# A change to a kernel

A Trainium2 kernel in raw Bass. Each change is traced through the code before it is run; then its result is given, and at the end why.

## The inputs

From the reference program:

~~~python
D_MODEL = 1024
BATCH = 1
SEQ = 512
DEPTH = 2
N_MIXERS = 2
S5_GROUP = 16
S5_GROUPS = D_MODEL // S5_GROUP
S5_STATE = 64
N_HEADS = 16
HEAD_DIM = D_MODEL // N_HEADS
IDX_HEADS = 8
IDX_DIM = 64
TOPK_MAX = 256
Q_BLOCK = 128
ROPE_THETA = 10000.0
D_FF = ((8 * D_MODEL // 3 + 255) // 256) * 256
N_S5 = (DEPTH + 1) // 2
N_DSA = DEPTH // 2
DSA_PROJ = 3 * D_MODEL + IDX_HEADS * IDX_DIM + IDX_DIM + IDX_HEADS
EPS = 1e-6
DEPTH_2 = 1
HEAD_DIM_2 = 64
MEM_LEN = 256
NORM_EPS = 1e-6
NEG = -1e30
SCALE = HEAD_DIM_2 ** -0.5
A_HEADS = 4
A_CONFIGS = ((128, 1), (512, 4), (2048, 16))
B_HEADS = 4
SB_BLOCK = 128
C_HEADS = 4
C_KV_HEADS = 2
C_WINDOW = 128
D_HEADS = 4
MOBA_BLOCK = 256
MOBA_TOPK = 3
MOBA_QCHUNK = 16
BAND_BLOCK = 128
REL_BUCKETS = 32
REL_MAX_DIST = 2048
A_BIAS_LO = 0
C_BIAS_LO = A_HEADS
D_BIAS_LO = A_HEADS + C_HEADS
REL_HEADS = A_HEADS + C_HEADS + D_HEADS
X_HEADS = 4
X_HEAD_DIM = 64
X_W = X_HEADS * X_HEAD_DIM
X_SCALE = X_HEAD_DIM ** -0.5
def setup_inputs(seed=0):
    out = dict(first_inputs(seed))
    for name, value in second_inputs(seed + 1).items():
        if name != "x":
            out[name + "_2"] = value
    return out
def setup_inputs(seed=0):
    import zlib
    import numpy as np
    out = dict(_drawn_inputs(seed))
    spreads = {}
    factors = {'s5_lambda_re': 8.0,
     'dsa_q_norm': 8.0,
     'dsa_k_norm': 8.0,
     'g_mix_2': 3.471,
     'g_group_2': 4.552,
     'sinks_2': 8.0,
     'g_cross_2': 8.0,
     'g_mem_2': 8.0,
     'g_mlp_2': 4.118,
     'g_final_2': 2.745}
    for name, (base, spread) in spreads.items():
        noise = np.random.default_rng([zlib.crc32(name.encode()), seed]).standard_normal(out[name].shape)
        drawn = base * np.exp(spread * noise) if base else spread * noise
        out[name] = jnp.asarray(drawn.astype(out[name].dtype))
    for name, factor in factors.items():
        out[name] = (out[name] * factor).astype(out[name].dtype)
    return out
~~~

## The kernel

This version passes the check below. Parts that the changes do not touch are left out, as marked.

~~~python
from contextlib import ExitStack
import numpy as np
import concourse.bass as bass
from concourse import mybir
F32 = mybir.dt.float32
F32R = mybir.dt.float32r
I32 = mybir.dt.int32
ALU = mybir.AluOpType
ACT = mybir.ActivationFunctionType
AX = mybir.AxisListType
P = 128
S = 512
D = 1024
TB = S // P
KT = D // P
# ... lines 16 to 20 left out
NC = S // CH
# ... lines 22 to 25 left out
HD = 64
NH = 16
NI = 8
TOPK = min(256, S // 4)
ROUNDS = TOPK // 8
DSA_W = 3 * D + NI * HD + HD + NI
# ... lines 32 to 39 left out
BIAS_W = S + P - 1
SLOT = 2048
GAINS = ["norm_mix0", "norm_mix1", "norm_ffn0", "norm_ffn1", "g_mix", "g_cross", "g_mem", "g_mlp", "g_group", "s5_d"]
def shape_constants():
# ... lines 44 to 47 left out
    ang = np.arange(S, dtype=f)[:, None] * inv[None, :]
# ... lines 49 to 81 left out
XO_SLOT = 112
# ... lines 83 to 85 left out
GLU_PANEL, FFN_PANEL, DSA_PANEL, WO_PANEL, VAB_PANEL = 0, [4, 16], 6, 14, 18
# ... lines 87 to 95 left out
def program(nc, w, out):
    with ExitStack() as ctx:
# ... lines 98 to 101 left out
        x_res = fixed("x_res", [P, TB, D])
        xT_hi = fixed("xT_hi", [P, KT, S], F32R)
        xT_lo = fixed("xT_lo", [P, KT, S], F32R)
        raw = fixed("raw", [P, 2, SLOT])
        w_hi = fixed("w_hi", [P, 2, SLOT], F32R)
        w_lo = fixed("w_lo", [P, 2, SLOT], F32R)
        arena = fixed("arena", [P, 2 * FT * S])
        spare = fixed("spare", [P, 3072])
        ident = fixed("ident", [P, P])
# ... lines 111 to 135 left out
        w_idx = fixed("w_idx", [P, TB, NI])
# ... lines 137 to 139 left out
        PS = ctx.enter_context(nc.psum_tensor("PS", [P, 8, 512], F32))
        KB = 1024
        region_at = {n: nc.lookup_mloc(t).addr for n, t in (
            ("arena", arena), ("spare", spare), ("x_hi", xT_hi), ("x_lo", xT_lo), ("w_hi", w_hi), ("w_lo", w_lo), ("raw", raw),
            ("x_res", x_res), ("rope", rope), ("rope_q", rope_q), ("rope_k", rope_k))}
        def place(name, where, at, shape, dt=F32):
            return nc.alloc_sbuf_tensor_at(name, shape, dt, offset=region_at[where] + at)
        u = place("u", "arena", 0, [NC, G, CH, GH])
        y = place("y", "arena", 0, [NC, NB, CH, P])
        xp = place("xp", "arena", 32 * KB, [NC, CH, D])
# ... lines 150 to 157 left out
        pw_r = place("pw_r", "spare", 0, [P, G, CH + 1])
        pw_i = place("pw_i", "spare", 2304, [P, G, CH + 1])
        pw_rs = place("pw_rs", "spare", 4608, [P, G, CH + 1])
        pw_is = place("pw_is", "spare", 6912, [P, G, CH + 1])
# ... lines 162 to 168 left out
        in_t = place("in_t", "w_hi", 0, [P, GB, 2, GP])
        taps = place("taps", "w_hi", 8 * KB, [P, GB, CH, GH])
        lag = place("lag", "w_hi", 12 * KB, [GH, GB, CH, GH])
        bar = place("bar", "w_lo", 0, [P, 2, G, GH])
        prod1 = place("prod1", "w_lo", 0, [P, G, NC // 4])
        prod2 = place("prod2", "w_lo", 4 * KB, [P, G, NC // 4])
        rot = place("rot", "rope_k", 0, [P, 3 * P + NC + GH])
        turns_i = place("turns_i", "w_lo", 0, [P, G // 2, NC], I32)
        turns = place("turns", "raw", 0, [P, G // 2, NC])
        v1 = place("v1", "w_lo", 0, [P, GB, NC])
        v2 = place("v2", "w_lo", 2 * KB, [P, GB, NC])
        glu_sg = place("glu_sg", "spare", 0, [P, 2, 256])
        glu_v = place("glu_v", "spare", 2 * KB, [P, 2, 256])
        z = place("z", "w_lo", 4 * KB, [P, GB, NC])
        cz = place("cz", "w_lo", 8 * KB, [P, GB, NC])
        sz = place("sz", "w_lo", 10 * KB, [P, GB, NC])
        states = place("states", "w_lo", 12 * KB, [P, GB, NC])
        skip = place("skip", "x_res", 0, [P, NB, GH])
        skip_v = place("skip_v", "x_res", 512, [P, NB])
        junk = place("junk", "arena", 16 * KB, [NC, D])
        g_row = place("g_row", "x_res", 8 * KB, [1, D])
        tmp_a = place("tmp_a", "x_res", 4 * KB, [P, GB, CH + 1, GH])
        taps_last = place("taps_last", "x_res", 4 * KB, [P, GB, CH, GH])
        FIRST_SLOTS = (GLU_SLOT + GLU_SLOTS, FFN_SLOT[0] + FT + 2 * len(FFN_DOWN), WO_SLOT + 4, HIN_SLOT)
        x_n = place("x_n", "arena", 0, [P, TB, D])
        x_out = place("x_out", "x_lo", 0, [P, TB, D])
        hT_hi = place("hT_hi", "arena", 0, [P, FT, S], F32R)
        hT_lo = place("hT_lo", "arena", FT * S * 4, [P, FT, S], F32R)
        gbuf = place("gbuf", "spare", 0, [P, 2, 2, 512])
        sq_junk = place("sq_junk", "spare", 8 * KB, [P, D])
        stage = place("stage", "arena", 0, [P, 2, TB, 512])
        qT = place("qT", "arena", 16 * KB, [P, KT, S])
        kT = place("kT", "arena", 32 * KB, [P, KT, S])
        v_dsa = place("v_dsa", "arena", 48 * KB, [P, TB, D])
        qiT = place("qiT", "arena", 64 * KB, [P, NI // 2, S])
        kiT = place("kiT", "arena", 72 * KB, [P, S])
# ... lines 205 to 210 stand in the diff
        BLK = [0, 0, 2 * P, 5 * P]
        score = place("score", "spare", 6 * KB, [P, 9 * P])
        ranked = place("ranked", "arena", 64 * KB, [P, 9 * P])
        chosen = place("chosen", "arena", 64 * KB + 36 * P, [P, 9 * P])
        equal = place("equal", "spare", 2 * KB, [P, 512])
        seen = place("seen", "spare", 4 * KB, [P, 512])
        probs = place("probs", "arena", 0, [P, 8, 512])
        probs_t = place("probs_t", "spare", 0, [P, 4, 512])
        taken = place("taken", "arena", 0, [P, 6, 512])
        stay = [place("stay0", "arena", 12 * KB, [P, 2, 512]), place("stay1", "spare", 8 * KB, [P, 2, 512])]
        o_stick = [place("o_stick0", "rope_k", 0, [P, S]), place("o_stick1", "arena", 86 * KB, [P, S])]
        squares = [place(f"squares{n}", where, at * KB, [P, S]) for n, (where, at) in enumerate((
            ("arena", 12), ("arena", 14), ("arena", 66), ("arena", 68), ("spare", 8), ("spare", 10), ("arena", 62), ("arena", 64)))]
        sum_rows = place("sum_rows", "spare", 0, [P, S])
        hqk = place("hqk", "arena", 16 * KB, [P, 16, S])
        v_ab = place("v_ab", "arena", 48 * KB, [P, TB, 512])
        v_cd = place("v_cd", "arena", 56 * KB, [P, TB, 384])
        bias = place("bias", "arena", 62 * KB, [P, NREL, S])
        basis = place("basis", "spare", 0, [BUCKETS + 3, BIAS_W])
        table = place("table", "spare", 3 * KB, [BUCKETS + 3, NREL])
        bias_v = place("bias_v", "spare", 4 * KB, [NREL, BIAS_W])
        bias_dram = nc.dram_tensor("bias_dram", (NREL, BIAS_W), F32, kind="Internal").ap()
        mem = place("mem", "w_hi", 0, [P, 2, D])
        mem_junk = place("mem_junk", "arena", 16 * KB, [P, D])
        mem_diag = place("mem_diag", "arena", 20 * KB, [P, 2, P])
        memT = place("memT", "w_lo", 8 * KB, [P, KT, MEM])
# ... lines 237 to 241 left out
        qxT = place("qxT", "arena", 66 * KB, [P, 2, S])
        g_last = place("g_last", "arena", 78 * KB, [P, D])
        w_raw = [sem("w_raw0"), sem("w_raw1")]
        w_rounded, w_split, w_used = sem("w_rounded"), sem("w_split"), sem("w_used")
        t_free, t_first = sem("t_free"), sem("t_first")
        n_free, n_ready = sem("n_free"), sem("n_ready")
# ... lines 248 to 338 left out
        HEAD_COLS = {"q0": 0, "q1": 512, "k0": D, "k1": D + 512, "v0": 2 * D, "v1": 2 * D + 512}
        def head_slot(name):
            return DSA_SLOT + 3 + 2 * HEADS.index(name)
        def head_panel(name):
            return DSA_PANEL + 2 + HEADS.index(name)
        def bank_freed(panel, tb):
            return TB + TB * panel + tb + 1
        @block.sync
        def _(sp):
# ... lines 348 to 365 left out
            def slot_free(g):
                sp.wait_ge(w_split, g - 1)
            def put(par, dst, src):
                sp.dma_start(dst, src).then_inc(w_raw[par], 16)
            def load_pair(par, a, b, n):
                v = raw[:, par, 0:KT * 2 * n].rearrange("p (k t n) -> p k t n", t=2, n=n)
                put(par, v[:, :, 0, :], a)
                put(par, v[:, :, 1, :], b)
            def load_rows(par, src, n):
                m = src.shape[1]
                v = raw[:, par, 0:m * n].rearrange("p (k n) -> p k n", n=n)
                put(par, v[:, 0:m // 2, :], src[:, 0:m // 2, :])
                put(par, v[:, m // 2:m, :], src[:, m // 2:m, :])
# ... lines 379 to 381 left out
            def glu_load(g, j, k):
                v = raw[:, g % 2, :].rearrange("p (k t n) -> p k t n", t=2, n=256)
                put(g % 2, v[:, :, 0, :], glu[:, k:k + 4, 256 * j:256 * j + 256])
                put(g % 2, v[:, :, 1, :], glu[:, k:k + 4, D + 256 * j:D + 256 * j + 256])
            for j in range(4):
                for k in range(0, KT, 4):
# ... lines 388 to 390 left out
                    if g == 0:
                        def table_copy(n):
                            side, gs = n // 2, slice(G // TABS * n, G // TABS * n + G // TABS)
                            of, to = slice(GP * side, GP * side + GP), slice(GP - GP * side, P - GP * side)
# ... lines 395 to 448 left out
            panel_loads(DSA_SLOT, w_in[:, :, 3 * D:3 * D + 512], 512)
            slot_free(DSA_SLOT + 2)
            load_rows((DSA_SLOT + 2) % 2, w_in[:, :, 3 * D + 512:DSA_W], DSA_W - 3 * D - 512)
# ... lines 452 to 503 left out
            load_rows(XO_SLOT % 2, tiles(w["w_xo_2"][0]), D)
            sp.dma_start(g_last[:, :], w["g_final_2"].rearrange("(a d) -> a d", a=1).broadcast_to([P, D])).then_inc(ld_last, 16)
# ... lines 506 to 525 left out
        def _(pool):
# ... lines 527 to 546 left out
            rsqrt(rstd[:, 32:34], ssq[:, 32:34], 2, 1.0 / D).then_inc(mem_rstd, 1)
            for half in range(2):
                rows = slice(CH // 2 * half, CH // 2 * half + CH // 2)
                pool.wait_ge(s5_sq, rows.stop)
                rsqrt(rstd[0:NC, rows], ssq[0:NC, rows], CH // 2, 1.0 / D, NC).then_inc(s5_rstd, 1)
            def split_rest(g, par):
                pool.wait_ge(w_rounded, g + 1)
                if isinstance(g, int) and g - 1 in FIRST_SLOTS:
                    pool.wait_ge(w_split, g)
                pool.tensor_tensor(w_lo[:, par, :], raw[:, par, :], f32(w_hi[:, par, :]), ALU.subtract).then_inc(w_split, 1)
# ... lines 557 to 583 left out
            def head_add(e):
                if e < TB:
                    pool.wait_ge(n_free, bank_freed(DSA_PANEL, e))
# ... lines 587 to 590 left out
            def key_rstd(n, panel, tb):
                if n < TB:
                    pool.wait_ge(n_free, bank_freed(panel, tb))
# ... lines 594 to 598 left out
            def query_rstd(tb):
                pool.wait_ge(n_free, bank_freed(head_panel("q1"), tb))
# ... lines 601 to 631 left out
            def invert_columns(units, u0):
                for e in range(len(units)):
                    c = slice(e % 8, e % 8 + 1)
# ... lines 635 to 664 left out
        def _(act):
            act.dma_start(ident[:, :], w["c_ident"]).then_inc(ld_const, 16)
# ... lines 667 to 688 left out
            act.activation(small[:, 1:3, :].rearrange("p a g -> p (a g)"), PS[:, 0, 0:2 * G], ACT.Copy).then_inc(s5_nat_sb, 1)
# ... lines 690 to 693 left out
            act.activation(b_n[:, :, :].rearrange("p g h -> p h g"),
                           PS[:, 1:3, :].rearrange("p b (h g) -> p (b h) g", g=G), ACT.Copy).then_inc(s5_nat_sb, 1)
            act.wait_ge(s5_nat, 3)
            act.activation(b_s[:, :, :].rearrange("p g h -> p h g"),
                           PS[:, 3:5, :].rearrange("p b (h g) -> p (b h) g", g=G), ACT.Copy).then_inc(s5_nat_sb, 1)
            act.wait_ge(gains_t, 1)
            act.activation(gains[:, :], PS[:, 0, 0:len(GAINS) * KT], ACT.Copy).then_inc(gains_sb, 1)
# ... lines 701 to 706 left out
            for m in range(2):
                act.activation(mem_diag[:, m, :], ident[:, :], ACT.Copy, scale=rstd[:, 32 + m:33 + m]).then_inc(mem_scale, 1)
            def mem_turned(i):
                act.wait_ge(mem_t, i + 1)
                for q in range(2):
                    k = 2 * i + q
                    ins = act.activation(memT[:, k, :], PS[:, 1 + i, MEM * q:MEM * q + MEM], ACT.Copy, scale=gains[:, 6 * KT + k:6 * KT + k + 1])
# ... lines 714 to 721 left out
            act.activation(b_s[:, 0:G // 2, :].rearrange("p g h -> p (g h)"), PS[:, 0, :], ACT.Copy)
            act.activation(b_s[:, G // 2:G, :].rearrange("p g h -> p (g h)"), PS[:, 7, :], ACT.Copy).then_inc(s5_bs, 1)
            square(4, 5)
            act.wait_ge(s5_nat, 4)
            act.activation(c_n[:, :, :].rearrange("p g h -> p (g h)"), PS[:, 5:7, :].rearrange("p b n -> p (b n)"), ACT.Copy).then_inc(s5_nat_sb, 1)
            act.wait_ge(s5_nat, 5)
            act.activation(c_s[:, :, :].rearrange("p g h -> p (g h)"), PS[:, 1:3, :].rearrange("p b n -> p (b n)"), ACT.Copy).then_inc(s5_nat_sb, 1)
            square(5, CH)
            def kv_copy(j):
                act.wait_ge(kv_done, j + 1)
                act.activation(kv_new[:, j, :], PS[:, 4 + 3 * j, :], ACT.Copy).then_inc(kv_sb, 1)
            act.wait_ge(s5_sq, CH)
            for s in range(CH):
# ... lines 735 to 737 left out
                act.activation(u[:, :, s, :], xp[:, s, :].rearrange("p (g h) -> p g h", h=GH), ACT.Copy,
# ... lines 739 to 743 left out
            def decay_out(b):
                if b >= 1:
                    act.wait_ge(s5_cz, b)
                act.activation(decay[:, :, 1:NC], r8[:, GB * b:GB * b + GB].unsqueeze(2).broadcast_to([P, GB, NC - 1]), ACT.Copy).then_inc(s5_dec, 1)
            def in_map_out(b):
# ... lines 749 to 751 left out
                act.activation(in_t[:, :, :, :], PS[:, 2:4, :].rearrange("p b (g r q) -> p (b g) r q", r=2, q=GP), ACT.Copy).then_inc(s5_int_sb, 1)
            def lag_out(b):
# ... lines 754 to 756 left out
                act.activation(lag[:, :, :, :].rearrange("p g t h -> p (g t h)"),
                               PS[0:GH, 0:2, :].rearrange("p b n -> p (b n)"), ACT.Copy).then_inc(s5_lag_sb, 1)
            def states_out(b):
# ... lines 760 to 762 left out
                act.activation(states[:, :, :].rearrange("p g c -> p (g c)"), PS[:, 5, :], ACT.Copy).then_inc(s5_x_sb, 1)
            def table(n):
                side, at = n // 2, G // TABS * (n % 2)
                rows, gs, of = slice(GP * side, GP * side + GP), slice(G // TABS * n, G // TABS * n + G // TABS), slice(at, at + G // TABS)
# ... lines 767 to 772 left out
            def round_slot(g, par, use):
                act.wait_ge(w_raw[par], use * 32)
                if not isinstance(g, int) or g >= 2:
                    act.wait_ge(w_used, g - 1)
                act.activation(w_hi[:, par, :], raw[:, par, :], ACT.Copy).then_inc(w_rounded, 1)
# ... lines 778 to 781 left out
            for q in range(8):
                act.wait_ge(s5_ut, q + 1)
                act.activation(uT[:, GB * q:GB * q + GB, :].rearrange("p g c -> p (g c)"), PS[:, TURN_BANKS[q], :], ACT.Copy).then_inc(s5_ut_sb, 1)
# ... lines 785 to 800 left out
            def turn_hi(j0, n, gain=None, width=S, dst=xT_hi, view=None, banks=4, k0=0, order=range(KT), at=0):
                for n_th in range(k0, n):
# ... lines 803 to 807 left out
                    act.activation(o, i, ACT.Copy, scale=1.0 if gain is None else gains[:, gain * KT + k:gain * KT + k + 1]).then_inc(x_hi_done, 1)
# ... lines 809 to 816 left out
            def norm_early(n, sem_x, value, cols=slice(0, 512)):
# ... lines 818 to 820 left out
            def square_row(n, tb, sem_x, value, cols=slice(512, D)):
                act.wait_ge(sem_x, value - (TB - 1 - tb))
                row_squares(2 * TB * n + TB + tb, tb, cols, tb)
            def right_row(n, tb):
                act.wait_ge(row_rstd, TB * n + tb + 1)
                act.activation(x_n[:, tb, 512:D], x_res[:, tb, 512:D], ACT.Copy, scale=rstd[:, tb:tb + 1]).then_inc(norm_right, 1)
            def norm_sq(n, sem_x, value, cols=slice(512, D)):
# ... lines 828 to 832 left out
            def half_hi(j0, gain, banks, i):
                act.wait_ge(turned, turns_until(j0) + i + 1)
                for q in range(2):
                    k, half = 2 * (i % 4) + q, slice(256 * (i // 4), 256 * (i // 4) + 256)
                    ins = act.activation(xT_hi[:, k, half], PS[:, banks[i], 256 * q:256 * q + 256], ACT.Copy,
# ... lines 838 to 858 left out
            def glu_gate(e):
                j, tb = divmod(e, TB)
                if tb < TB - 1:
                    act.wait_ge(n_ready, 3 * (GLU_PANEL + j) + tb + 1)
                else:
                    act.wait_ge(w_used, GLU_SLOT + 2 * j + 2)
                if e >= 2:
                    act.wait_ge(n_free, TB + e - 1)
# ... lines 867 to 872 left out
            norm_early(0, glu_done, 3 * TB, slice(0, 768))
            round_run(8, 1)
            last = (glu_done, 4 * TB, slice(768, D))
# ... lines 876 to 894 left out
            def ffn_act(layer):
# ... lines 896 to 906 left out
                norm_early(1 + 2 * layer, n_free, TB * (FFN_PANEL[layer] + 2))
                round_run(g0 + FT + 2 + m, m - 1)
                norm_halves(1 + 2 * layer, n_free, TB * (FFN_PANEL[layer] + 3), (2, 5)[layer] * KT, (1, 4)[layer],
                            (2 * PANEL_BANKS, FIRST_BANKS + LATE_BANKS)[layer], g0 + FT + 1 + 2 * m)
            ffn_act(0)
            def panel_wait(ni, tb, g_last_slot):
                if tb < TB - 1:
                    act.wait_ge(n_ready, 3 * ni + tb + 1)
                else:
                    act.wait_ge(w_used, g_last_slot + 1)
            def head_turned(pi, dst, at):
                for j in range(4):
                    act.wait_ge(head_t, 4 * pi + j + 1)
                    act.activation(dst[:, at + j, :], PS[:, j, :], ACT.Copy).then_inc(head_t_sb, 1)
            def head_square(name, tb):
                n = TB * ("q0", "q1", "k0", "k1").index(name) + tb
                if n >= 2:
                    prev = n - 2
                    act.wait_ge(n_free, bank_freed(head_panel(("q0", "q1", "k0", "k1")[prev // TB]), prev % TB))
                panel_wait(head_panel(name), tb, head_slot(name) + 1)
                act.activation(head_sq[:, n % 2, :], PS[:, 4 + tb, :], ACT.Square).then_inc(head_sq_done, 1)
            def key_scale(n):
                st = stage[:, (3 + n // TB) % 2, n % TB, :]
                if n < TB:
                    act.wait_ge(head_added, 3 * TB + n + 1)
                else:
                    act.wait_ge(n_free, bank_freed(head_panel("k1"), n - TB))
                act.wait_ge(head_rstd, n + 1)
                for h in range(8):
                    cols = slice(HD * h, HD * h + HD)
                    ins = act.activation(st[:, cols], st[:, cols], ACT.Copy, scale=head_rs[:, n % TB, h:h + 1])
                ins.then_inc(head_done, 1)
            def index_relu(e):
                n = P * (e // NI + 2)
                act.wait_ge(idx_dot, e + 1)
                act.activation(PS[:, e % 4, 0:n], PS[:, e % 4, 0:n], ACT.Relu, scale=HD ** -0.5).then_inc(idx_relu, 1)
# ... lines 943 to 949 stand in the diff
            g = head_slot("q0")
            head_turned(0, qiT, 0)
            act.wait_ge(ki_t, 1)
            act.activation(kiT[:, :], PS[:, 0, :], ACT.Copy).then_inc(ki_t_sb, 1)
            for i in range(4):
                index_relu(i)
            round_run(g + 2, 1)
            for tb in range(TB):
                head_square("q0", tb)
                index_relu(2 * tb + 4)
                index_relu(2 * tb + 5)
            round_run(g + 3, 1)
            g = head_slot("q1")
            for i in range(12, 3 * NI):
                index_relu(i)
            round_run(g + 2, 1)
            head_square("q1", 0)
            head_square("q1", 1)
            head_turned(1, qT, 0)
            head_square("q1", 2)
            head_square("q1", 3)
            round_run(g + 3, 1)
            def values_out(name, first, last):
                c = 512 * int(name[1])
                for tb in range(first, last):
                    panel_wait(head_panel(name), tb, head_slot(name) + 1)
                    act.activation(v_dsa[:, tb, c:c + 512], PS[:, 4 + tb, :], ACT.Copy).then_inc(n_free, 1)
# ... lines 977 to 1003 left out
            def exponent(units, u0, t, ring):
                cols, c, sink = units[t][1].shape[1], slice(t % 8, t % 8 + 1), units[t][6]
# ... lines 1006 to 1013 left out
            def columns_act(units, u0, columns, ring=8, gained=False, ahead=0):
                n = len(units) // 2
                def turned_copy(p):
# ... lines 1017 to 1020 left out
                    act.activation(probs_t[:, s:s + 2, 0:cols], PS[:, 4:6, 0:cols], ACT.Copy).then_inc(col_turn_sb, 1)
                def columns_hi(g):
                    o, i = columns(xT_hi, g)
                    act.wait_ge(col_pv, u0 // 2 + 4 * g + 4)
                    if gained:
                        act.activation(squares[SOFT_TILES[g]][:, :], i, ACT.Square).then_inc(soft_sq, 1)
                        act.activation(o, i, ACT.Copy, scale=group_gain(SOFT_TILES[g])).then_inc(x_hi_done, 1)
                    else:
                        act.activation(o, i, ACT.Copy).then_inc(x_hi_done, 1)
# ... lines 1030 to 1048 left out
            norm_early(2, n_free, TB * (WO_PANEL + 2))
            round_run(WO_SLOT + 4, 1)
            norm_halves(2, n_free, TB * (WO_PANEL + 3), 4 * KT, 3, FIRST_BANKS + LATE_BANKS, WO_SLOT + 5)
            ffn_act(1)
            def tiles_out(g, ti, dst, scale=1.0, width=S, pair=None, between=None):
                pair = ti % 2 if pair is None else pair
                act.wait_ge(t_first, ti + 1)
                act.activation(dst[:, 0, :], PS[:, 2 * pair, 0:width], ACT.Copy, scale=scale).then_inc(xq_sb, 1)
                if between is not None:
                    between()
                act.wait_ge(w_used, g + 1)
                act.activation(dst[:, 1, :], PS[:, 2 * pair + 1, 0:width], ACT.Copy, scale=scale).then_inc(t_free, 1)
            def tile_out(name, t):
# ... lines 1062 to 1064 left out
                else:
                    act.wait_ge(w_used, g + 1)
                ins = act.activation(hqk[:, at + t, :], PS[:, 2 * (ti % 2) + t, :], ACT.Copy, scale=HD ** -0.5 if name[1] == "q" else 1.0)
                if t == 1:
                    ins.then_inc(t_free, 1)
            def panel_out(panel, g, dst, n):
                for tb in range(TB):
                    panel_wait(panel, tb, g)
                    act.activation(dst[:, tb, :], PS[:, 4 + tb, 0:n], ACT.Copy).then_inc(n_free, 1)
# ... lines 1074 to 1083 left out
            def stick_copy(t):
# ... lines 1085 to 1088 left out
                act.activation(probs_t[:, t % 4, 0:cols], PS[:, 6, 0:cols], ACT.Copy).then_inc(st_turn_sb, 1)
            def stick_out(i):
                act.wait_ge(st_pv, 4 * i + 4)
                act.activation(o_stick[i][:, :], PS[:, 7, :], ACT.Copy).then_inc(st_out, 1)
# ... lines 1093 to 1104 left out
            act.activation(bias_v[:, 0:512], PS[0:NREL, 4, :], ACT.Copy)
            act.activation(bias_v[:, 512:BIAS_W], PS[0:NREL, 5, 0:BIAS_W - 512], ACT.Copy).then_inc(bias_row_sb, 1)
# ... lines 1107 to 1118 left out
            act.dma_start(bias[:, :, :], bass.AP(tensor=bias_dram.tensor, offset=0, ap=[[1, P], [BIAS_W, NREL], [1, S]]))\
# ... lines 1120 to 1138 left out
            act.activation(sum_rows[:, :], PS[:, 5, :], ACT.Copy).then_inc(grp_row, 1)
            act.wait_ge(grp_sum, 2)
            act.activation(ssq[:, 16:32], PS[:, 5, :].rearrange("p (a b) -> p a b", b=32)[:, :, 0], ACT.Copy).then_inc(grp_sq, 1)
            round_run(HOUT_SLOT + 2, 2)
            norm_early(4, n_free, TB * (HOUT_PANEL + 2))
            round_run(HOUT_SLOT + 4, 1)
            norm_sq(4, n_free, TB * (HOUT_PANEL + 3))
# ... lines 1146 to 1153 left out
            norm_early(5, n_free, TB * (XO_PANEL + 2))
            norm_sq(5, n_free, TB * (XO_PANEL + 3))
            turn_hi(X_MLP, KT, gain=7, banks=8)
            round_run(XO_SLOT + 2, 1)
            for part in range(MLP_PARTS):
                g0, t0, h0 = MLP_SLOT[part], MLP_TILE[part], MLP_HID[part]
                with act.Fori(0, MT // 4) as i:
                    for j in range(2):
# ... lines 1162 to 1165 left out
                        act.wait_ge(w_used, i * 2 + (g0 + j + 1))
# ... lines 1167 to 1170 left out
                if part:
                    norm_early(6, n_free, TB * (MLP_PANEL[1] + 2))
                round_run(g0 + MT // 2 + 2 + MT // 4, MT // 4)
            norm_sq(6, n_free, TB * (MLP_PANEL[1] + 3))
        @block.vector
        def _(dve):
# ... lines 1177 to 1186 left out
            dve.memset(neg_max[:, 1:2], 0.0).then_inc(n_free, TB)
# ... lines 1188 to 1264 left out
            for side in range(2):
                rows, gs = slice(GP * side, GP * side + GP), slice(G // 2 * side, G // 2 * side + G // 2)
# ... lines 1267 to 1276 left out
            def output_map(b):
                o = out_a[b % 3]
                gs = slice(GB * b, GB * b + GB)
# ... lines 1280 to 1286 left out
            def input_map(b):
                gs = slice(GB * b, GB * b + GB)
# ... lines 1289 to 1295 left out
            def rotate_in(b):
                gs = slice(GB * b, GB * b + GB)
# ... lines 1298 to 1368 left out
            def norm_halves(n, add, j0, gain, banks):
                g = FIRST_SLOTS[n]
                dve.wait_ge(w_rounded, g + 1)
                dve.wait_ge(w_split, g)
                tt(w_lo[:, g % 2, :], raw[:, g % 2, :], f32(w_hi[:, g % 2, :]), ALU.subtract).then_inc(w_split, 1)
# ... lines 1374 to 1389 left out
            def glu_add(e):
                j, tb = divmod(e, TB)
                dve.wait_ge(glu_sig, e + 1)
                tt(glu_v[:, e % 2, :], PS[:, 4 + tb, 0:256], glu_sg[:, e % 2, :], ALU.mult).then_inc(n_free, 1)
                dve.wait_ge(n_free, TB + e + 1)
# ... lines 1395 to 1399 left out
            def add_row(ni, g_done, cols, tb, extra=0):
                if tb < TB - 1:
                    dve.wait_ge(n_ready, ni * 3 + (tb + 1 + extra))
                else:
                    dve.wait_ge(w_used, g_done)
                tt(x_res[:, tb, cols], x_res[:, tb, cols], PS[:, 4 + tb, :], ALU.add).then_inc(n_free, 1)
# ... lines 1406 to 1410 left out
            def ffn_dve(layer):
                t0, h0 = FFN_TILE[layer], FFN_HID[layer]
                g0 = FFN_SLOT[layer]
                with dve.Fori(0, FT // 2) as i:
                    for j in range(2):
                        pair = (t0 + j) % 2
                        dve.wait_ge(w_used, i * 2 + (g0 + j + 1))
# ... lines 1418 to 1442 left out
            def last_keys(tb):
# ... lines 1444 to 1455 left out
                tt(stage[:, 0, tb, :], ps, head_s[:, tb, :], ALU.add).then_inc(n_free, 1)
            def scale_keys(tb):
                st = stage[:, 0, tb, :].rearrange("p (h d) -> p h d", d=HD)
                dve.wait_ge(head_rstd, TB + tb + 1)
                dve.wait_ge(n_free, bank_freed(head_panel("k1"), tb))
# ... lines 1461 to 1472 left out
            def head(name, tb):
# ... lines 1474 to 1480 left out
                dve.tensor_reduce(sums, head_sq[:, n % 2, :].rearrange("p (h d) -> p h d", d=HD), AX.X, ALU.add).then_inc(n_free, 1)
            for tb in range(TB):
                if tb < TB - 1:
                    dve.wait_ge(n_ready, 3 * DSA_PANEL + tb + 1)
                else:
                    dve.wait_ge(w_used, DSA_SLOT + 2)
                head_turn(tb, rope, tb).then_inc(n_free, 1)
# ... lines 1488 to 1581 left out
            dve.wait_ge(idx_sum, 3 * NI)
# ... lines 1583 to 1621 left out
            def stick_rows(p):
# ... lines 1623 to 1626 left out
                if i == 0:
                    dve.wait_ge(st_out, 2)
                    dve.wait_ge(w_used, VCD_SLOT + 2)
                tt(squares[k][:, :], o, o, ALU.mult).then_inc(stick_sq, 1)
                link(ts(xT_hi[:, k, :], o, group_gain(k), None, ALU.mult))
                stt(xT_lo[:, k, :], o, group_gain(k), f32(xT_hi[:, k, :]), ALU.mult, ALU.subtract).then_inc(stick_x, 1)
# ... lines 1633 to 1635 left out
            for c, (j, s, tb, i) in enumerate(HOUT_STEPS):
                slot = 2 * j + s
                if tb == TB - 1 and i == 1:
                    dve.wait_ge(w_used, HOUT_SLOT + slot + 1)
# ... lines 1640 to 1645 left out
                if hout_last((j, s, tb, i)):
                    ins.then_inc(n_free, 1)
# ... lines 1648 to 1653 left out
            for j in range(2):
                for tb in range(TB):
                    if j == 1 and tb == TB - 1:
                        dve.wait_ge(w_used, XO_SLOT + 1)
                    else:
                        dve.wait_ge(n_ready, 3 * XO_PANEL - 6 + TB * j + tb + 1)
                    xs = x_res[:, tb, 512 * j:512 * j + 512]
                    tt(xs, xs, PS[:, 4 + tb, :], ALU.add).then_inc(n_free, 1)
# ... lines 1662 to 1664 left out
            for part in range(MLP_PARTS):
# ... lines 1666 to 1678 left out
                for i in range(2):
                    add_panel(i + MLP_PANEL[part], i * m + (g0 + MT // 2 + m), slice(512 * i, 512 * i + 512), -5,
                              norm=6 if part and i else None)
        @block.tensor
        def _(pe):
            mm, tr = pe.matmul, pe.transpose
            id64 = ident[0:64, 0:64]
            pe.wait_ge(ld_const, 16 * 2)
            pe.wait_ge(ld_lam, 16 * 4)
            for j in range(2):
                ins = tr(PS[:, 0, G * j:G * j + G], nat_l[:, j, :, :].rearrange("g a p -> g (a p)"), id64)
            ins.then_inc(s5_nat, 1)
            pe.wait_ge(ld_b, 16 * 3)
            for order, bank in ((0, 1), (1, 3)):
                for h in range(GH):
                    ins = tr(PS[:, bank + h // 8, G * (h % 8):G * (h % 8) + G],
# ... lines 1695 to 1698 left out
            tr(PS[:, 0, 0:len(GAINS) * KT], gain_rows[:, :], ident[0:len(GAINS) * KT, 0:len(GAINS) * KT]).then_inc(gains_t, 1)
# ... lines 1700 to 1719 left out
            for b in range(NB):
                ins = tr(PS[:, 5 + b // 4, P * (b % 4):P * (b % 4) + P], nat_c[:, b, 0:2, :].rearrange("g a p -> g (a p)"), ident[:, :])
            ins.then_inc(s5_nat, 1)
            pe.wait_ge(mem_t_sb, 2)
            for b in range(NB):
                ins = tr(PS[:, 1 + b // 4, P * (b % 4):P * (b % 4) + P], nat_c[:, b, 1:3, :].rearrange("g a p -> g (a p)"), ident[:, :])
# ... lines 1726 to 1750 left out
            def s5_in_turn(b):
# ... lines 1752 to 1754 left out
                for g in range(GB):
                    ins = tr(PS[:, 2 + g // 4, P * (g % 4):P * (g % 4) + P], in_w[:, g, :, :].rearrange("p s h -> p (s h)"), ident[:, :])
                ins.then_inc(s5_int, 1)
            def s5_lags(b):
# ... lines 1759 to 1765 left out
                for half in range(2):
                    o = PS[0:GH, half, :].rearrange("p (g n) -> p g n", n=P)[:, :, 0:GH]
                    ins = mm(o, skip[:, b, :], ident[:, 64 * half:64 * half + 64].rearrange("p (g h) -> p g h", h=GH), start=False, stop=True)
# ... lines 1769 to 1776 left out
            def s5_rotate_in(b):
# ... lines 1778 to 1781 left out
                mm(PS[:, bank, :], ident[:, :], v1[:, :, :].rearrange("p g c -> p (g c)"), start=True, stop=False)
                mm(PS[:, bank, :], rot[:, 0:P], v2[:, :, :].rearrange("p g c -> p (g c)"), start=False, stop=True).then_inc(s5_w, 1)
            def s5_rotate_out(b):
# ... lines 1785 to 1787 left out
                mm(PS[:, 5, :], ident[:, :], cz[:, :, :].rearrange("p g c -> p (g c)"), start=True, stop=False)
# ... lines 1789 to 1795 left out
            for q in range(8):
# ... lines 1797 to 1802 left out
                for g in range(GB):
                    ins = tr(PS[:, TURN_BANKS[q], NC * g:NC * g + NC], u[:, GB * q + g, :, :].rearrange("p t h -> p (t h)"), id64)
# ... lines 1805 to 1809 left out
            def s5_turn(first, last):
                for b in range(first, last):
# ... lines 1812 to 1814 left out
                    for s in range(CH):
                        ins = tr(PS[:, b % 4, NC * s:NC * s + NC], y[:, b, s, :], id64)
# ... lines 1817 to 1832 left out
            def three(o, wgt_hi, wgt_lo, x_hi, x_lo, weights_stay, first, last):
                for n, (a, c) in enumerate(((wgt_hi, x_hi), (wgt_lo, x_hi), (wgt_hi, x_lo))):
                    ins = mm(o, a if weights_stay else c, c if weights_stay else a,
                             start=first and n == 0, stop=last and n == 2)
                return ins
            def n_slot(g, par, ni, ks, hi, lo, first, last, n=512, tbs=TB, inc=1, turns=None, after=None):
                pe.wait_ge(w_split, g + 1)
                for tb in range(tbs):
                    if turns is not None:
                        pe.wait_ge(x_lo_done, turns[tb])
                    if first:
                        pe.wait_ge(n_free, ni * TB + (tb + 1))
                    for j, k in enumerate(ks):
                        cols = slice(n * j, n * j + n)
                        ins = three(PS[:, 4 + tb, 0:n], w_hi[:, par, cols], w_lo[:, par, cols],
                                    hi[:, k, P * tb:P * tb + P], lo[:, k, P * tb:P * tb + P], False,
                                    first and j == 0, last and j == len(ks) - 1)
                    if tb == tbs - 1:
                        ins.then_inc(w_used, 1)
                    elif last:
                        ins.then_inc(n_ready, inc)
                    if after is not None:
                        after(tbs * last + tb)
            def t_slot(g, par, ti, pair, hi, lo, width=S, step=(2 * P, P), turns=None, after=None):
                pe.wait_ge(w_split, g + 1)
                pe.wait_ge(t_free, ti + 1)
                def tile(t, k):
                    at = step[0] * k + step[1] * t
                    cols = slice(at, at + P)
                    ins = three(PS[:, 2 * pair + t, 0:width], w_hi[:, par, cols], w_lo[:, par, cols],
                                hi[:, k, 0:width], lo[:, k, 0:width], True, k == 0, k == KT - 1)
                    if k == KT - 1:
                        ins.then_inc(w_used if t else t_first, 1)
# ... lines 1866 to 1887 left out
            def half_turn(n, tb, banks, j0, freed=None):
                pe.wait_ge(norm_left, TB * n + tb + 1)
                pe.wait_ge(norm_right, TB * n + tb + 1)
                if freed is not None and tb == 2:
                    pe.wait_ge(n_free, freed)
                for i in range(4):
                    if tb == 2 and banks[4 + i] in banks[0:4]:
                        pe.wait_ge(x_lo_done, j0 + banks.index(banks[4 + i]) + 1)
                    for q in range(2):
                        k, at = 2 * i + q, 256 * q + P * (tb % 2)
                        ins = tr(PS[:, banks[4 * (tb // 2) + i], at:at + P], x_n[:, tb, P * k:P * k + P], ident[:, :])
                    if tb % 2:
                        ins.then_inc(turned, 1)
            def n_slot_halves(g, par, ni, ks, hi, lo, n, banks, j0):
                pe.wait_ge(w_split, g + 1)
                for tb in range(TB):
                    for j, k in enumerate(ks):
                        if tb == TB - 1 and j == 2:
                            half_turn(n, 1, banks, j0)
                        cols = slice(512 * j, 512 * j + 512)
                        ins = three(PS[:, 4 + tb, :], w_hi[:, par, cols], w_lo[:, par, cols],
                                    hi[:, k, P * tb:P * tb + P], lo[:, k, P * tb:P * tb + P], False, False, j == len(ks) - 1)
                    ins.then_inc(w_used if tb == TB - 1 else n_ready, 1)
                    if tb == 2:
                        half_turn(n, 0, banks, j0)
            def t_slot_halves(g, par, ti, n, j0, freed):
                banks = FIRST_BANKS + LATE_BANKS
                pe.wait_ge(w_split, g + 1)
                pe.wait_ge(t_free, ti + 1)
                def tile(t, k, half):
                    cols, width = slice(256 * k + P * t, 256 * k + P * t + P), slice(256 * half, 256 * half + 256)
                    return three(PS[:, t, width], w_hi[:, par, cols], w_lo[:, par, cols],
                                 xT_hi[:, k, width], xT_lo[:, k, width], True, k == 0, k == KT - 1)
# ... lines 1921 to 1936 left out
                ins.then_inc(w_used, 1)
            def n_slot_first(g, par, ni, n, j0):
                banks = 2 * PANEL_BANKS
                pe.wait_ge(w_split, g + 1)
                def rows(i, tb):
                    pe.wait_ge(x_lo_done, j0 + 4 * (tb // 2) + i + 1)
                    if i == 0:
                        pe.wait_ge(n_free, ni * TB + tb + 1)
                    for k in (2 * i, 2 * i + 1):
                        cols = slice(512 * k, 512 * k + 512)
                        ins = three(PS[:, 4 + tb, :], w_hi[:, par, cols], w_lo[:, par, cols],
                                    xT_hi[:, k, P * tb:P * tb + P], xT_lo[:, k, P * tb:P * tb + P], False, k == 0, False)
# ... lines 1949 to 1958 left out
                rows(1, 3).then_inc(w_used, 1)
            for j in range(4):
                for k in range(2 if j < 3 else 1):
                    g = GLU_SLOT + 2 * j + k
                    n_slot(g, g % 2, GLU_PANEL + j, range(4 * k, 4 * k + 4), xT_hi, xT_lo, k == 0, k == 1,
                           turns=None if j else [4 * k + 4] * TB)
            g = GLU_SLOT + 7
            n_slot_halves(g, g % 2, GLU_PANEL + 3, range(4, KT), xT_hi, xT_lo, 0, FIRST_BANKS + LATE_BANKS, KT)
            def turn_normed(n, upper_first=False):
                def turn(k, tb):
                    ins = tr(PS[:, k, P * tb:P * tb + P], x_n[:, tb, P * k:P * k + P], ident[:, :])
# ... lines 1970 to 1990 left out
            def ffn_pe(layer, n, j0, freed):
                g0, t0, h0 = FFN_SLOT[layer], FFN_TILE[layer], FFN_HID[layer]
                t_slot_halves(g0, g0 % 2, t0, n, j0, freed)
                t_slot(g0 + 1, (g0 + 1) % 2, t0 + 1, 1, xT_hi, xT_lo)
                with pe.Fori(0, FT // 2 - 1) as i:
                    for j in range(2):
                        t_slot(i * 2 + (g0 + j + 2), (g0 + j) % 2, i * 2 + (t0 + j + 2), (t0 + j) % 2, xT_hi, xT_lo)
                g0 += FT
                m = len(FFN_DOWN)
                for i in range(2):
                    k = 0
                    for j, rows in enumerate(FFN_DOWN):
# ... lines 2003 to 2006 left out
                                          (2 * PANEL_BANKS, FIRST_BANKS + LATE_BANKS)[layer], (2, 5)[layer] * KT)
                        else:
                            n_slot(g, g % 2, ni, range(k, k + rows), hT_hi, hT_lo, j == 0, j == m - 1)
                        k += rows
            ffn_pe(0, 0, KT, TB * (GLU_PANEL + 5))
            def panel(g0, ni, n=512, after=None):
                for k in range(2):
                    n_slot(g0 + k, (g0 + k) % 2, ni, range(4 * k, 4 * k + 4), xT_hi, xT_lo, k == 0, k == 1, n, after=after)
            def turn_heads(pi):
                if pi < 3:
                    pe.wait_ge(head_added, TB * (pi + 1))
                else:
                    pe.wait_ge(head_done, TB * (pi - 2) - (2 if pi == 4 else 0))
                if pi == 4:
                    pe.wait_ge(key_scaled, 2)
                if pi in (2, 3):
                    pe.wait_ge(idx_chosen, pi - 1)
                for j in range(4):
                    if pi >= 1:
                        pe.wait_ge(head_t_sb, 4 * (pi - 1) + j + 1)
                    for tb in range(TB):
                        ins = tr(PS[:, j, P * tb:P * tb + P], stage[:, pi % 2, tb, P * j:P * j + P], ident[:, :])
                    ins.then_inc(head_t, 1)
# ... lines 2030 to 2036 stand in the diff
                        pe.wait_ge(head_t_sb, 4)
                        pe.wait_ge(ki_t_sb, 1)
                    if i >= 2:
                        pe.wait_ge(idx_sum, 2 * i - 2)
                    for e in (2 * i, 2 * i + 1):
                        b, h = e // NI + 1, e % NI
                        half = slice(HD * (h % 2), HD * (h % 2) + HD)
                        mm(PS[:, e % 4, 0:P * (b + 1)], qiT[half, h // 2, P * b:P * b + P], kiT[half, 0:P * (b + 1)],
# ... lines 2045 to 2050 stand in the diff
                    pe.wait_ge(head_t_sb, 1)
                    for tb in range(TB):
                        ins = tr(PS[:, 0, P * tb:P * tb + P], ki_st[:, tb, :, :].rearrange("p a d -> p (a d)"), ident[:, :])
                    ins.then_inc(ki_t, 1)
                if place == 3:
                    index_dots((0, 1))
                if place >= 4:
                    index_dots((place - 2,))
            def index_rest(place):
                if place < 4:
                    index_dots(((6,), (7, 8), (9, 10), (11,))[place])
                if place == 5:
                    pe.wait_ge(idx_sum, 3 * NI)
                    turn_heads(1)
            panel(head_slot("q0"), head_panel("q0"), after=index_first)
            panel(head_slot("q1"), head_panel("q1"), after=index_rest)
            panel(head_slot("v0"), head_panel("v0"))
            turn_heads(2)
            panel(head_slot("k0"), head_panel("k0"))
            panel(head_slot("k1"), head_panel("k1"))
            turn_heads(3)
            def columns_dot(units, u0, s_read, t):
                q, k, half = units[t][0], units[t][1], HD * (t % 2)
# ... lines 2074 to 2076 left out
            def columns_pe(units, u0, j0, s_read, banks=None, ring=8, ahead=0):
                n = len(units) // 2
                def turn(e):
                    pe.wait_ge(col_norm, u0 + e + 1)
                    for j in range(len(units[e][3])):
                        ins = tr(PS[:, 4 + e % 2, P * j:P * j + P], probs[:, e % ring, P * j:P * j + P], ident[:, :])
# ... lines 2083 to 2093 left out
                for p in range(n + 3):
# ... lines 2095 to 2097 left out
                    if p == 2 and banks is not None:
                        pe.wait_ge(n_free, banks)
# ... lines 2100 to 2114 left out
            columns_pe(dsa_units, DSA_UNIT, 3 * KT, col_max, TB * (DSA_PANEL + 9), ahead=2)
            g, last = WO_SLOT, 3 * KT + KT
            n_slot(g, g % 2, WO_PANEL, range(4), xT_hi, xT_lo, True, False, turns=[last - 4, last - 4, last - 1, last])
            n_slot(g + 1, (g + 1) % 2, WO_PANEL, range(4, KT), xT_hi, xT_lo, False, True, turns=[last] * TB)
            g = WO_SLOT + 2
            n_slot(g, g % 2, WO_PANEL + 1, range(4), xT_hi, xT_lo, True, False)
            n_slot_halves(g + 1, (g + 1) % 2, WO_PANEL + 1, range(4, KT), xT_hi, xT_lo, 2, FIRST_BANKS + LATE_BANKS, 4 * KT)
            ffn_pe(1, 2, 4 * KT, TB * (WO_PANEL + 3))
            def hin_tile(name, turns=None, after=None):
                g, ti, _, _ = HIN_TILES[name]
                t_slot(g, g % 2, ti, ti % 2, xT_hi, xT_lo, step=(192, 64) if name == "ck" else (256, P), turns=turns, after=after)
            def stick_dots(p):
                if p == 0:
                    pe.wait_ge(n_free, TB * (VAB_PANEL + 2))
# ... lines 2129 to 2133 left out
            def stick_turn(t):
# ... lines 2135 to 2137 left out
                for j in range(len(stick_units[t][3])):
                    ins = tr(PS[:, 6, P * j:P * j + P], taken[:, t % 6, P * j:P * j + P], ident[:, :])
# ... lines 2140 to 2189 left out
            def turn_sums():
                pe.wait_ge(grp_row, 1)
                for tb in range(TB):
                    ins = tr(PS[:, 5, P * tb:P * tb + P], sum_rows[:, P * tb:P * tb + P], ident[:, :])
                ins.then_inc(grp_sum, 1)
            for c, (j, s, tb, i) in enumerate(HOUT_STEPS):
                g, bank = HOUT_SLOT + 2 * j + s, HOUT_BANKS[c % 8]
                par = g % 2
                if tb == 0 and i == 0:
                    pe.wait_ge(w_split, g + 1)
# ... lines 2200 to 2207 left out
                if c >= 8:
                    past = HOUT_STEPS[c - 8]
                    if hout_last(past):
                        pe.wait_ge(n_free, bank_freed(HOUT_PANEL + past[0], past[2]))
                    else:
                        pe.wait_ge(ho_free, hout_freed(c - 8))
                for hp in range(2):
                    k, cols = 2 * HOUT_GROUPS[s][i] + hp, slice(512 * (2 * i + hp), 512 * (2 * i + hp) + 512)
                    ins = three(PS[:, bank, :], w_hi[:, par, cols], w_lo[:, par, cols], xT_hi[:, k, P * tb:P * tb + P],
                                xT_lo[:, k, P * tb:P * tb + P], False, hp == 0, hp == 1)
                ins.then_inc(w_used if tb == TB - 1 and i == 1 else ho_ready, 1)
# ... lines 2219 to 2229 left out
            t_slot(XQ_SLOT, XQ_SLOT % 2, XQ_TILE, 0, xT_hi, xT_lo, turns=X_XQ + KT, after=mem_ahead)
            pe.wait_ge(t_free, XQ_TILE + 3)
            columns_pe(mem_units, MEM_UNIT, X_MEM, col_prob, ahead=1)
            par = XO_SLOT % 2
            pe.wait_ge(w_split, XO_SLOT + 1)
            def xo_part(j, tb, k):
                if k == 0:
                    pe.wait_ge(n_free, TB * (XO_PANEL + j) + tb + 1)
                pe.wait_ge(x_lo_done, X_MEM + 1 + (k if tb < 3 else 1))
                cols = slice(D * k + 512 * j, D * k + 512 * j + 512)
                ins = three(PS[:, 4 + tb, :], w_hi[:, par, cols], w_lo[:, par, cols],
                            xT_hi[:, k, P * tb:P * tb + P], xT_lo[:, k, P * tb:P * tb + P], False, k == 0, k == 1)
                if k == 1:
                    ins.then_inc(w_used if j == 1 and tb == TB - 1 else n_ready, 1)
# ... lines 2244 to 2250 left out
            for part in range(MLP_PARTS):
                g0, t0, h0 = MLP_SLOT[part], MLP_TILE[part], MLP_HID[part]
                with pe.Fori(0, MT // 4) as i:
                    for j in range(2):
                        t_slot(i * 2 + (g0 + j), (g0 + j) % 2, i * 2 + (t0 + j), j, xT_hi, xT_lo,
# ... lines 2256 to 2258 left out
                with pe.Fori(0, 2) as i:
                    for j in range(m):
                        pe.wait_ge(hid_done, h0 + 2 * j + 4)
                        n_slot(i * m + (g0 + j), (g0 + j) % 2, i + MLP_PANEL[part], range(4 * j, 4 * j + 4), hT_hi, hT_lo,
# ... lines 2263 to 2269 left out
def kernel(**inputs):
# ... lines 2271 to 2280 left out
    out = nc.dram_tensor("out_x", (S, D), F32, kind="ExternalOutput").ap()
# ... lines 2282 to 2284 left out
~~~

## The check

Each version is built for the chip and then run in the instruction-level simulator with its race detector on. The run must end, and the outputs must be finite and agree with the reference within bounds. A version can fail by a data race, a semaphore race, a deadlock, NaN or inf, wrong values, a read of memory that it has not written, or a refusal by the build. The simulator fills memory that was never written with NaN and refuses most reads of bytes that still belong to an earlier tile.

## Change 1, to the kernel above

~~~diff
--- before.py
+++ after.py
@@ -205,6 +205,7 @@
         head_s = place("head_s", "arena", 74 * KB, [P, TB, 512])
         head_sq = place("head_sq", "arena", 82 * KB, [P, 2, 512])
         ki_raw = place("ki_raw", "spare", 0, [P, TB, HD + NI])
+        ki_wide = place("ki_wide", "spare", 4 * KB, [HD + NI, S])
         ki_n = place("ki_n", "spare", 8 * KB, [P, TB, HD])
         ki_c = place("ki_c", "spare", 1152, [P, TB, HD])
         ki_st = place("ki_st", "spare", 9 * KB, [P, TB, 2, HD])
@@ -943,7 +944,10 @@
             g = DSA_SLOT
             round_run(g + 2, 2)
             act.wait_ge(w_used, g + 3)
-            act.activation(ki_raw[:, :, :], PS[:, 4:8, 0:HD + NI], ACT.Copy).then_inc(n_free, TB)
+            act.wait_ge(n_free, bank_freed(DSA_PANEL, TB - 1))
+            act.activation(ki_wide[:, :], PS[0:HD + NI, 4, :], ACT.Copy).then_inc(n_free, TB - 1)
+            act.wait_ge(n_ready, 3 * (DSA_PANEL + 1) + 3)
+            act.activation(ki_raw[:, :, :], PS[:, 7, 0:TB * (HD + NI)].rearrange("p (t n) -> p t n", n=HD + NI), ACT.Copy).then_inc(n_free, 1)
             act.wait_ge(n_free, bank_freed(DSA_PANEL + 1, TB - 1))
             act.activation(ki_c[:, :, :], ki_raw[:, :, 0:HD], ACT.Square).then_inc(ki_squared, 1)
             round_run(g + 4, 1)
@@ -2030,7 +2034,21 @@
             g = DSA_SLOT
             n_slot_first(g, g % 2, DSA_PANEL, 1, 2 * KT)
             n_slot(g + 1, (g + 1) % 2, DSA_PANEL, range(4, KT), xT_hi, xT_lo, False, True, turns=[3 * KT] * TB)
-            n_slot(g + 2, (g + 2) % 2, DSA_PANEL + 1, range(KT), xT_hi, xT_lo, True, True, DSA_W - 3 * D - 512)
+            def key_columns(g):
+                par, n = g % 2, HD + NI
+                pe.wait_ge(w_split, g + 1)
+                pe.wait_ge(n_free, bank_freed(DSA_PANEL, 0))
+                for k in range(KT):
+                    cols = slice(n * k, n * k + n)
+                    ins = three(PS[0:n, 4, :], w_hi[:, par, cols], w_lo[:, par, cols], xT_hi[:, k, :], xT_lo[:, k, :], True, k == 0, k == KT - 1)
+                ins.then_inc(w_used, 1)
+            def key_rows():
+                n = HD + NI
+                pe.wait_ge(n_free, bank_freed(DSA_PANEL + 1, TB - 2))
+                for tb in range(TB):
+                    ins = tr(PS[:, 7, n * tb:n * tb + n], ki_wide[:, P * tb:P * tb + P], ident[0:n, 0:n])
+                ins.then_inc(n_ready, TB - 1)
+            key_columns(g + 2)
             def index_dots(dots):
                 for i in dots:
                     if i == 0:
@@ -2045,6 +2063,7 @@
                            start=True, stop=True).then_inc(idx_dot, 1)
             def index_first(place):
                 if place == 0:
+                    key_rows()
                     turn_heads(0)
                 if place == 2:
                     pe.wait_ge(ki_done, 2)
~~~

### Trace

**Step 1, the hunks.**
- 205: new name `ki_wide`, [72, 512] fp32, at spare + 4 KB.
- 943: the single ACT copy of banks 4 to 7 becomes two. Bank 4 rows 0:72 go to `ki_wide` (n_free +3), then bank 7 columns 0:288 go to `ki_raw` (n_free +1). New waits on n_free and n_ready.
- 2030: `n_slot` for slot g+2 becomes `key_columns` (bank 4, w_used +1). `key_rows` is defined: four transposes into bank 7, n_ready +3.
- 2045: `key_rows()` is called at place 0 of `index_first`.

**Step 2, bytes of `ki_wide`.** Each partition holds 512*4 = 2048 B, so spare bytes 4096 to 6144 of 12288. Neighbours of the phase: `ki_raw` 0 to 1152, `ki_c` 1152 to 2176, `ki_n` 8192 to 9216, `ki_st` 9216 to 11264. None overlap. `score` starts at 6144, exactly at the end. `seen` occupies the same 4 to 6 KB, and `gbuf` covers 0 to 8 KB.
Could `gbuf` still be read? It belongs to the first FFN's hidden tiles. Those feed the down panels, then the norm, then xT, then slot g+2, and ACT waits `w_used, g + 3` before writing. That chain orders it.
Could `seen` be written before the transposes read `ki_wide`? Selection needs scores, which need `index_dots`. PE issues these after `key_rows`, and they depend on `ki_done`, derived from `ki_raw`, which is copied only after n_ready reports the transposes. The writes of `seen` itself are not printed; an early fill there cannot be excluded.

**Step 3, the product.** `three(PS[0:n, 4, :], w_hi..., w_lo..., xT_hi[:, k, :], xT_lo[:, k, :], True, ...)`. With `weights_stay` True each call is mm(o, weight, x): stationary [128, 72], moving [128, 512], output [72, 512]. That is 2 KiB per partition, one full bank, and 512 moving columns, at the limit and legal. Operand columns are n*k to n*k+72, k = 0: 0:72, k = 4: 288:360, k = 7: 504:576. This matches `load_rows`' "(k n)" layout with n = DSA_W - 3D - 512 = 3656 - 3584 = 72. Start is true only at k = 0, n = 0, and stop only at k = 7, n = 2.
The Trainium skill's PSUM page says has_written works per 32-row quadrant: M = 72 marks rows 72 to 95 too. Does later work accumulate there? The next matmul into bank 4 is q0's tb 0, with first true, which clears the bank. Rows 72 to 95 are never read from this product.
The x data: slot g+1 already waited `turns=[3 * KT] * TB`, so every tile is there.

**Step 4, n_free before the product.** DSA_PANEL = 6, so `bank_freed(6, tb)` = 4+24+tb+1 = 29, 30, 31, 32. `key_columns` waits 29: DVE has left bank 4. DVE may still be in banks 5 to 7, and PE touches only bank 4. The old code's waits for 30 to 32 are gone, so w_used can now reach g+3 while DVE is still on tb 3. DVE's own wait there is `w_used, DSA_SLOT + 2`, a lower bound that remains true.
Could ACT's increment then mix with DVE's? If ACT added 3 at n_free = 29, waits for 30 to 32 would be met falsely. The added `act.wait_ge(n_free, bank_freed(DSA_PANEL, TB - 1))` demands 32 first; DVE's four increments are all in. Counts run 32, 35, 36, the same total as before.

**Step 5, PE into bank 4 again and the transposes.** q0 is panel 8. `n_slot` waits 8*4+tb+1 = 33, 34, 35, 36. tb 0 needs 33, reachable only through ACT's +3 at 35, fired when the bank 4 read is complete. So bank 4 is free. Then `after(0)`: k = 0 has last False, giving place 0, and `key_rows` waits `bank_freed(7, 2)` = 35: `ki_wide` complete. At k = 1 places are 4 to 7, so it runs once.
Transposes: tb 0 reads `ki_wide[:, 0:128]`, writes [128, 72] at columns 0:72; tb 3 writes 216:288. Total 288 of 512 words, bank 7. Input partitions 72, identity [0:72, 0:72], both from partition 0, all fp32. All 72 rows by 512 columns were written by the copy, so there is no unwritten input. Bank 7's DVE reader ended by 32. q0's open accumulation is in bank 4, and transposes clearing bits in bank 7 leave it alone.

**Step 6, n_ready.** Panels give 3 each, so after panel 6 it stands at 21. `key_rows` puts +3 on the last transpose: 24. The PE page states matmuls complete in program order, so the last one covers all four. ACT waits 3*7+3 = 24. q0's own increments start at 25, on the last slot (k = 1), matching `panel_wait` 3*8+tb+1. Only PE increments it.
ACT reads bank 7. PE's next writes are bank 5 (34) and bank 6 (35), then bank 7 at tb 3 with wait 36. That arrives only after ACT's `ki_raw` copy. No bank is shared.

**Step 7, layout.** `PS[:, 7, 0:288]` viewed as "(t n)", n = 72, gives [128, 4, 72], the shape of `ki_raw`. Element (p, t, n) is ki_wide[n, 128t+p], the token row the old copy gave. The ACT `Square` waits 36, the second copy's increment.

**Step 8, a cycle?** ACT now stalls on n_ready 24, which needs PE past q0's tb 0, thus `w_split >= g+4`. Slot g+3 must be rounded and split. `round_run(g + 2, 2)` rounds g+2 and g+3 before ACT's stall; rounding g+3 waits w_used g+2, from slot g+1. Loading g+3 needs w_split g+2. The split is on Pool or DVE. If Pool had placed the key statistics ahead of the split of g+3, the ring would close: statistics need `ki_squared`, after `ki_raw`. Pool's order there is left out. Nothing printed shows such placement. For e < TB `head_add` waits only 29 to 32.
`turn_heads(0)` comes after `key_rows`, and needs head_added 4.

**Step 9, slot reuse.** `round_run(g + 4, 1)` overwrites g+2's parity and waits w_used g+3, put on the last of `key_columns`' matmuls. Exactly one w_used increment exists for the slot, so later counts are unchanged.

**Step 10, weighing.** The riskiest access is the PE transpose into bank 7 with its source `ki_wide`; `pe.wait_ge(n_free, bank_freed(DSA_PANEL + 1, TB - 2))` closes it. The semaphore overlap is closed by ACT's wait for 32. What remains is the unprinted Pool order (a deadlock) and unprinted uses of spare 4 to 6 KB. No printed line gives a fault, so the forecast is a pass.

Verdict before the run: it passes the check (chance of passing: 83 in 100).

### Result

The version passed the check.

## Why change 1 passed

A near version failed with a semaphore race:

~~~text
SemaphoreRace: Activation (I-2158) increments semaphore 107:n_free from 32 to 35 and is not ordered after Pool (I-1001)'s wait for it >= 30, which can be met by DVE (I-4204) (incremented it to 30) and also by this update: on hardware the wait may pass after either.
~~~

From that version to this one:

~~~diff
--- before.py
+++ after.py
@@ -945,4 +945,5 @@
             round_run(g + 2, 2)
             act.wait_ge(w_used, g + 3)
+            act.wait_ge(n_free, bank_freed(DSA_PANEL, TB - 1))
             act.activation(ki_wide[:, :], PS[0:HD + NI, 4, :], ACT.Copy).then_inc(n_free, TB - 1)
             act.wait_ge(n_ready, 3 * (DSA_PANEL + 1) + 3)
~~~

The weak place is the shared counter `n_free`. DVE raises it to 29, 30, 31 and 32 as it leaves the four banks of panel 6, and Pool's `head_add` waits for those values one by one. Before the change, `n_slot` for slot g+2 waited on PE for 29 to 32, so ACT's wait on `w_used` carried all four DVE increments. `key_columns` waits only for `bank_freed(DSA_PANEL, 0)` = 29, so `w_used` no longer shows that DVE has finished.

The near version's ACT then adds `TB - 1` = 3 with nothing ordering it after DVE's later increments. The message names this: ACT's step from 32 to 35 against Pool's wait for 30, which should mean DVE's increment. That run did reach 32 first, but at 29 the addition would give 32 and release Pool early; that order was not run.

`act.wait_ge(n_free, bank_freed(DSA_PANEL, TB - 1))` puts ACT's increment after DVE's increment to 32, so only DVE can first satisfy the waits for 29 to 32. The deciding rule behind the message: a wait must not be one that a second update can also meet when that update is ordered neither after the wait nor after the increments that the wait counts.

The data path holds too. PE waits for 35 before `key_rows` reads `ki_wide`, ACT waits for `n_ready` 24 before reading bank 7, and PE waits for 36 before writing that bank again. Whether a chip agrees was not run.

The trace in hindsight. The forecast was right. Step 4 decided it: it saw that PE's waits for 30 to 32 were gone and closed the shared counter with ACT's wait for 32. Step 6 has one false statement, "PE's next writes are bank 5 (34) and bank 6 (35)": `turn_heads(0)` follows `key_rows()` at once and writes banks 0 to 3 first. The wait for 36 before bank 7 stands. Steps 2 and 8 rested on left-out lines, an early fill of `seen` and Pool's order around the split of g+3. In the simulator the result settles both: no race on those bytes was reported and the run ended.

To carry over. When a block of per-bank waits is replaced by one wait on an engine, check whether later increments of the same semaphore by another engine were ordered only through the removed waits.
